# Expert-routing stage: scratch buffers moved onto idle memory and the parked score tiles double-buffered

A Trainium2 kernel in raw Bass, reviewed for correctness before it was run.

## The reference

~~~python
import jax
import jax.numpy as jnp
from jax import lax
import numpy as np
D_MODEL = 1024
BATCH = 1
SEQ = 512
DEPTH = 1
GRID_W = 64
CTX_LEN = 256
D_A = 1024
HEAD_A = 64
N_HEADS_A = D_A // HEAD_A
DECAY_LORA = 64
ICLR_LORA = 64
GATE_LORA = 128
N_DIR = 2
D_B = 512
POOL_WINDOWS = (2, 4, 8, 16)
POOL_GROUP = D_B // len(POOL_WINDOWS)
N_BRANCH = 2
PEER_HEADS = 8
PEER_NKEYS = 128
PEER_EXPERTS = PEER_NKEYS * PEER_NKEYS
PEER_QDIM = 256
PEER_HALF = PEER_QDIM // 2
PEER_TOPK = 16
PEER_BLOCK = 128
RMS_EPS = 1e-6
GN_EPS = 64e-5
L2_EPS = 1e-12
SHIFT_COLS = 3 * D_A + N_DIR * DECAY_LORA + N_DIR * ICLR_LORA + GATE_LORA
IN_COLS = SHIFT_COLS + D_B + N_BRANCH * D_MODEL
kernel_name = 'hybrid_rwkv7_pool_peer_dit_block'
def rms_norm(x, g):
    xf = x.astype(jnp.float32)
    y = xf * lax.rsqrt(jnp.mean(xf * xf, axis=-1, keepdims=True) + RMS_EPS)
    return (y * g.astype(jnp.float32)).astype(x.dtype)
def ada_split(cond, w_mod, b_mod):
    m = jax.nn.silu(cond) @ w_mod + b_mod
    return jnp.split(m, 6, axis=-1)
def token_shift_mix(z, mu):
    prev = jnp.pad(z[:, :-1], ((0, 0), (1, 0), (0, 0)))
    nxt = jnp.pad(z[:, 1:], ((0, 0), (0, 1), (0, 0)))
    return z + mu * (0.5 * (prev + nxt) - z)
def split_heads(t):
    return t.reshape(t.shape[:-1] + (N_HEADS_A, HEAD_A))
def rwkv_prepare(zs, w0, w2, a0, a2, g2, k_k, k_a):
    B, T, _ = zs.shape
    bounds = [int(b) for b in np.cumsum([0, D_A, D_A, D_A, N_DIR * DECAY_LORA, N_DIR * ICLR_LORA, GATE_LORA])]
    r, k, v, wd, ad, gd = [zs[..., bounds[i]:bounds[i + 1]] for i in range(6)]
    wd = wd.reshape(B, T, N_DIR, DECAY_LORA)
    ad = ad.reshape(B, T, N_DIR, ICLR_LORA)
    w_log = -jax.nn.softplus(-(w0 + jnp.einsum('btdl,dlc->btdc', jnp.tanh(wd), w2))) - 0.5
    decay = jnp.exp(-jnp.exp(w_log.astype(jnp.float32)))
    iclr = jax.nn.sigmoid(a0 + jnp.einsum('btdl,dlc->btdc', ad, a2))
    gate = jax.nn.sigmoid(gd) @ g2
    kk = split_heads(k * k_k).astype(jnp.float32)
    kk = kk * lax.rsqrt(jnp.maximum(jnp.sum(kk * kk, axis=-1, keepdims=True), L2_EPS * L2_EPS))
    k_dir = k[:, :, None, :] * (1.0 + (iclr - 1.0) * k_a)
    return dict(r=split_heads(r), k_dir=split_heads(k_dir), v=split_heads(v), kk=kk,
                decay=split_heads(decay), iclr=split_heads(iclr), gate=gate)
def both_directions(t, per_dir):
    f, b = (t[:, :, 0], t[:, :, 1]) if per_dir else (t, t)
    return jnp.stack([f, b[:, ::-1]], axis=2).astype(jnp.float32).swapaxes(0, 1)
def rwkv_step(S, inp):
    r, w, k, v, a, b = inp
    sa = jnp.einsum('bdhvk,bdhk->bdhv', S, a)
    S = S * w[..., None, :] + sa[..., None] * b[..., None, :] + v[..., None] * k[..., None, :]
    return S, jnp.einsum('bdhvk,bdhk->bdhv', S, r)
def rwkv_scan(S0, prep):
    xs = (both_directions(prep['r'], False),
          both_directions(prep['decay'], True),
          both_directions(prep['k_dir'], True),
          both_directions(prep['v'], False),
          -both_directions(prep['kk'], False),
          both_directions(prep['kk'][:, :, None] * prep['iclr'], True))
    S, ys = lax.scan(rwkv_step, S0, xs)
    ys = ys.swapaxes(0, 1)
    return S, ys[:, :, 0] + ys[:, ::-1, 1]
def rwkv_readout(y, prep, r_k, ln_w, ln_b, w_a_out):
    dt = prep['gate'].dtype
    mu = jnp.mean(y, axis=-1, keepdims=True)
    var = jnp.mean(jnp.square(y - mu), axis=-1, keepdims=True)
    yn = ((y - mu) * lax.rsqrt(var + GN_EPS)).reshape(y.shape[:2] + (D_A,))
    yn = yn * ln_w.astype(jnp.float32) + ln_b.astype(jnp.float32)
    k_b = jnp.mean(prep['k_dir'], axis=2)
    bonus = jnp.sum(prep['r'] * k_b * split_heads(r_k), axis=-1, keepdims=True) * prep['v']
    out = (yn.astype(dt) + bonus.reshape(y.shape[:2] + (D_A,))) * prep['gate']
    return out @ w_a_out
def box_mean_grid(u, window, rows):
    B, T, C = u.shape
    g = u.astype(jnp.float32).reshape(B, rows, GRID_W, C)
    P = jnp.pad(jnp.cumsum(jnp.cumsum(g, axis=1), axis=2), ((0, 0), (1, 0), (1, 0), (0, 0)))
    half = window // 2
    ri = jnp.arange(rows)
    ci = jnp.arange(GRID_W)
    r0, r1 = jnp.clip(ri - half, 0, rows), jnp.clip(ri + half, 0, rows)
    c0, c1 = jnp.clip(ci - half, 0, GRID_W), jnp.clip(ci + half, 0, GRID_W)
    corner = lambda ra, ca: jnp.take(jnp.take(P, ra, axis=1), ca, axis=2)
    s = corner(r1, c1) - corner(r0, c1) - corner(r1, c0) + corner(r0, c0)
    cnt = ((r1 - r0)[:, None] * (c1 - c0)[None, :]).astype(jnp.float32)[None, :, :, None]
    return (s / cnt).reshape(B, T, C).astype(u.dtype) - u
def window_mean_seq(u, window):
    T = u.shape[1]
    P = jnp.pad(jnp.cumsum(u.astype(jnp.float32), axis=1), ((0, 0), (1, 0), (0, 0)))
    t = jnp.arange(T)
    lo, hi = jnp.clip(t - window // 2, 0, T), jnp.clip(t + window // 2, 0, T)
    s = jnp.take(P, hi, axis=1) - jnp.take(P, lo, axis=1)
    return (s / (hi - lo).astype(jnp.float32)[None, :, None]).astype(u.dtype) - u
def pool_branch(u, mean_fn, w_pool, pool_scale, w_b_out):
    outs = [jnp.einsum('btc,cd->btd', mean_fn(u[..., j * POOL_GROUP:(j + 1) * POOL_GROUP], win), w_pool[j])
            for j, win in enumerate(POOL_WINDOWS)]
    return (jnp.concatenate(outs, axis=-1) * pool_scale) @ w_b_out
def merge_branches(z, ya, mean_fn, b_gate, w_pool, pool_scale, w_b_out, w_o):
    yb = pool_branch(z[..., SHIFT_COLS:SHIFT_COLS + D_B], mean_fn, w_pool, pool_scale, w_b_out)
    gates = jax.nn.sigmoid(z[..., SHIFT_COLS + D_B:] + b_gate)
    m = gates[..., :D_MODEL] * ya + gates[..., D_MODEL:] * yb
    return m @ w_o
def peer_ffn(h, w_q, sub_keys, u_emb, v_emb):
    B, T, D = h.shape
    hb = h.reshape(-1, PEER_BLOCK, D)
    def block(xb):
        n = xb.shape[0]
        q = (xb @ w_q).reshape(n, PEER_HEADS, 2, PEER_HALF)
        s = jnp.einsum('nhpq,hpkq->nhpk', q, sub_keys)
        sv, si = lax.top_k(s, PEER_TOPK)
        cand = sv[:, :, 0, :, None] + sv[:, :, 1, None, :]
        cand_idx = si[:, :, 0, :, None] * PEER_NKEYS + si[:, :, 1, None, :]
        cs, ci = lax.top_k(cand.reshape(n, PEER_HEADS, PEER_TOPK * PEER_TOPK), PEER_TOPK)
        idx = jnp.take_along_axis(cand_idx.reshape(n, PEER_HEADS, -1), ci, axis=-1)
        gate = jax.nn.softmax(cs.astype(jnp.float32), axis=-1).astype(xb.dtype)
        ue = jnp.take(u_emb, idx, axis=0)
        act = jax.nn.gelu(jnp.einsum('nhed,nd->nhe', ue, xb), approximate=False)
        ve = jnp.take(v_emb, idx, axis=0)
        return jnp.einsum('nhe,nhed->nd', gate * act, ve)
    return lax.map(block, hb).reshape(B, T, D)
def setup_inputs(seed: int = 0) -> dict:
    key = jax.random.key(seed)
    ks = list(jax.random.split(key, 32))
    L, D = DEPTH, D_MODEL
    def nrm(i, shape, scale):
        return jax.random.normal(ks[i], shape, jnp.float32) * scale
    return {
        'x': nrm(0, (BATCH, SEQ, D), 1.0),
        'c': nrm(1, (BATCH, D), 1.0),
        'ctx': nrm(2, (BATCH, CTX_LEN, D), 1.0),
        'c_ctx': nrm(3, (D,), 1.0),
        'w_mod': nrm(4, (L, D, 6 * D), 0.5 * D ** -0.5),
        'b_mod': nrm(5, (L, 6 * D), 0.02),
        'g_pre_mix': 1.0 + nrm(6, (L, D), 0.05),
        'g_post_mix': 1.0 + nrm(7, (L, D), 0.05),
        'g_pre_ffn': 1.0 + nrm(8, (L, D), 0.05),
        'g_post_ffn': 1.0 + nrm(9, (L, D), 0.05),
        'w_in': nrm(10, (L, D, IN_COLS), D ** -0.5),
        'b_gate': nrm(11, (L, N_BRANCH * D), 0.02),
        'mu_shift': jax.random.uniform(ks[12], (L, SHIFT_COLS), jnp.float32),
        'w0': jax.random.uniform(ks[13], (L, N_DIR, D_A), jnp.float32, -6.0, -1.0),
        'w2': nrm(14, (L, N_DIR, DECAY_LORA, D_A), 0.1 * DECAY_LORA ** -0.5),
        'a0': nrm(15, (L, N_DIR, D_A), 0.1),
        'a2': nrm(16, (L, N_DIR, ICLR_LORA, D_A), 0.1 * ICLR_LORA ** -0.5),
        'g2': nrm(17, (L, GATE_LORA, D_A), GATE_LORA ** -0.5),
        'k_k': 0.85 + nrm(18, (L, D_A), 0.05),
        'k_a': 1.0 + nrm(19, (L, D_A), 0.05),
        'r_k': nrm(20, (L, D_A), 0.1),
        'ln_x_w': 1.0 + nrm(21, (L, D_A), 0.05),
        'ln_x_b': nrm(22, (L, D_A), 0.02),
        'w_a_out': nrm(23, (L, D_A, D), D_A ** -0.5),
        'w_pool': nrm(24, (L, len(POOL_WINDOWS), POOL_GROUP, POOL_GROUP), POOL_GROUP ** -0.5),
        'pool_scale': 1.0 + nrm(25, (L, D_B), 0.05),
        'w_b_out': nrm(26, (L, D_B, D), D_B ** -0.5),
        'w_o': nrm(27, (L, D, D), D ** -0.5),
        'peer_wq': nrm(28, (L, D, PEER_HEADS * PEER_QDIM), D ** -0.5),
        'peer_keys': nrm(29, (L, PEER_HEADS, 2, PEER_NKEYS, PEER_HALF), PEER_HALF ** -0.5),
        'peer_u': nrm(30, (L, PEER_EXPERTS, D), D ** -0.5),
        'peer_v': nrm(31, (L, PEER_EXPERTS, D), D ** -0.5),
    }
def reference(x, c, ctx, c_ctx, w_mod, b_mod, g_pre_mix, g_post_mix, g_pre_ffn, g_post_ffn,
              w_in, b_gate, mu_shift, w0, w2, a0, a2, g2, k_k, k_a, r_k, ln_x_w, ln_x_b,
              w_a_out, w_pool, pool_scale, w_b_out, w_o, peer_wq, peer_keys, peer_u, peer_v):
    rows = x.shape[1] // GRID_W
    grid_mean = lambda u, win: box_mean_grid(u, win, rows)
    state0 = jnp.zeros((x.shape[0], N_DIR, N_HEADS_A, HEAD_A, HEAD_A), jnp.float32)
    for l in range(DEPTH):
        last = l == DEPTH - 1
        sh1, sc1, gt1, sh2, sc2, gt2 = [t[:, None, :] for t in ada_split(c, w_mod[l], b_mod[l])]
        csh1, csc1, cgt1, csh2, csc2, cgt2 = ada_split(c_ctx, w_mod[l], b_mod[l])
        hx = rms_norm(x, g_pre_mix[l]) * (1.0 + sc1) + sh1
        hc = rms_norm(ctx, g_pre_mix[l]) * (1.0 + csc1) + csh1
        zx = hx @ w_in[l]
        zc = hc @ (w_in[l][:, :SHIFT_COLS] if last else w_in[l])
        rw = (w0[l], w2[l], a0[l], a2[l], g2[l], k_k[l], k_a[l])
        prep_c = rwkv_prepare(token_shift_mix(zc[..., :SHIFT_COLS], mu_shift[l]), *rw)
        prep_x = rwkv_prepare(token_shift_mix(zx[..., :SHIFT_COLS], mu_shift[l]), *rw)
        state_ctx, yc = rwkv_scan(state0, prep_c)
        _, yx = rwkv_scan(state_ctx, prep_x)
        ro = (r_k[l], ln_x_w[l], ln_x_b[l], w_a_out[l])
        ya_x = rwkv_readout(yx, prep_x, *ro)
        mix_x = merge_branches(zx, ya_x, grid_mean, b_gate[l], w_pool[l], pool_scale[l], w_b_out[l], w_o[l])
        x = x + gt1 * rms_norm(mix_x, g_post_mix[l])
        hx2 = rms_norm(x, g_pre_ffn[l]) * (1.0 + sc2) + sh2
        x = x + gt2 * rms_norm(peer_ffn(hx2, peer_wq[l], peer_keys[l], peer_u[l], peer_v[l]), g_post_ffn[l])
        if not last:
            ya_c = rwkv_readout(yc, prep_c, *ro)
            mix_c = merge_branches(zc, ya_c, window_mean_seq, b_gate[l], w_pool[l], pool_scale[l], w_b_out[l], w_o[l])
            ctx = ctx + cgt1 * rms_norm(mix_c, g_post_mix[l])
            hc2 = rms_norm(ctx, g_pre_ffn[l]) * (1.0 + csc2) + csh2
            ctx = ctx + cgt2 * rms_norm(peer_ffn(hc2, peer_wq[l], peer_keys[l], peer_u[l], peer_v[l]), g_post_ffn[l])
    return x
_drawn_inputs = setup_inputs
def setup_inputs(seed=0):
    import zlib
    import numpy as np
    out = dict(_drawn_inputs(seed))
    spreads = {}
    factors = {'g_post_ffn': 3.79, 'b_gate': 3.617, 'w2': 5.135, 'ln_x_b': 3.492}
    for name, (base, spread) in spreads.items():
        noise = np.random.default_rng([zlib.crc32(name.encode()), seed]).standard_normal(out[name].shape)
        drawn = base * np.exp(spread * noise) if base else spread * noise
        out[name] = jnp.asarray(drawn.astype(out[name].dtype))
    for name, factor in factors.items():
        out[name] = (out[name] * factor).astype(out[name].dtype)
    return out
~~~

## The kernel before

This version passed the check below.

Parts that the change does not touch are left out, as marked.

~~~python
import itertools
import numpy as np
import concourse.bass as bass
from concourse import mybir
from contextlib import ExitStack
FP32 = mybir.dt.float32
F32R = mybir.dt.float32r
U32 = mybir.dt.uint32
ALU = mybir.AluOpType
ACT = mybir.ActivationFunctionType
AX = mybir.AxisListType
P = 128
D = 1024
KT = D // P
SEQ, CTX = 512, 256
T = CTX + SEQ
TT = SEQ // P
XT = T // P
HEAD = 64
NPAIR = D // P
NDIR = 2
CHUNK = 64
NC = T // CHUNK
CC = CTX // CHUNK
NE = NDIR * NC // 2
XN = NE * 2 * CHUNK
HB = 32
MODG = 12
GRID_W = 64
ROWS = SEQ // GRID_W
WINDOWS = (2, 4, 8, 16)
NEXP = 16384
HEADS, TOPK, NKEYS = 8, 16, 128
SCR = ICR = 4
SLOTS = HEADS * TOPK
RMS_EPS, GN_EPS, L2_EPS2 = 1e-6, 64e-5, 1e-24
DECAY_C = float(np.exp(-0.5))
GV_C, GV_CCTX, GV_BMOD = 0, 8, 16
GV_GPM, GV_GPOM, GV_GPF, GV_GPOF = 64, 72, 80, 88
GV_MUL, GV_BG, GV_PS, GV_N = 96, 99, 115, 119
PV_MU, PV_W0, PV_KK, PV_KA, PV_RK, PV_LNW, PV_LNB, PV_N = 0, 3, 7, 8, 9, 10, 11, 12
RC_R = 0
RC_A = RC_R + NDIR * SEQ
RC_K = RC_A + NDIR * T
RC_B = RC_K + NDIR * T
RC_V = RC_B + NDIR * T
RC_EC = RC_V + NDIR * T
RC_BO = RC_EC + NDIR * NC
RC_GA = RC_BO + SEQ
RC_N = RC_GA + SEQ
# ... lines 51 to 67 left out
def build(nc, x, ctx_in, c_in, gvec_in, wmod, wrow_in, wlora_in, wpair_in, pvec_in, lora_in, wz_in, wpool_in,
          invcnt_in, wb_in, wa_in, wo_in, wq_in, keys_in, uv_in, out):
    record = nc.dram_tensor("pair_record", (NPAIR, P, RC_N), FP32, kind="Internal").ap()
    x_dram = nc.dram_tensor("x_dram", (NPAIR, P, XN), FP32, kind="Internal").ap()
    ga_dram, gb_dram = (nc.dram_tensor(n, (NPAIR, P, SEQ), FP32, kind="Internal").ap() for n in ("ga_dram", "gb_dram"))
    yb_dram = nc.dram_tensor("yb_dram", (NPAIR, P, SEQ), FP32, kind="Internal").ap()
    rows_dram = nc.dram_tensor("rows_dram", (4, D), FP32, kind="Internal").ap()
    x2_dram, h2_dram = (nc.dram_tensor(n, (TT, P, D), FP32, kind="Internal").ap() for n in ("x2_dram", "h2_dram"))
    scores_dram = nc.dram_tensor("scores_dram", (TT - 1, P, 2 * HEADS * NKEYS), FP32, kind="Internal").ap()
# ... lines 77 to 81 left out
    with top:
        def sb(stack, name, shape, dt=FP32):
            return stack.enter_context(nc.sbuf_tensor(name, shape, dt))
        def sem(stack, name):
# ... lines 86 to 88 left out
            stage_sems[stack].append(nc.alloc_semaphore(name=name))
            return stage_sems[stack][-1]
        bank = [top.enter_context(nc.psum_tensor(f"bank{i}", [P, 512], FP32)) for i in range(8)]
# ... lines 92 to 124 left out
def front(nc, sb, sem, g):
    gv, mod, ident, blk, bank = (g[k] for k in ("gv", "mod", "ident", "blk", "bank"))
    hc_hi, hc_lo, hx_hi, hx_lo = (g[k] for k in ("hc_hi", "hc_lo", "hx_hi", "hx_lo"))
    NB, CG = 4, 4
    GW = P // CG
    with ExitStack() as st:
# ... lines 131 to 146 left out
        BY_ACT = (0, 1, 2)
        BY_DVE = (3, 4, 5)
# ... lines 149 to 151 left out
        with nc.Block() as block:
# ... lines 153 to 205 left out
            def _(dve):
# ... lines 207 to 222 left out
                def ready(b):
                    C = slice(2 * b, 2 * b + 2)
# ... lines 225 to 305 left out
def project(nc, sb, sem, g):
    gv, ident, blk, bank, record, rows_dram = (g[k] for k in ("gv", "ident", "blk", "bank", "record", "rows_dram"))
    tokens = ((g["hc_hi"], g["hc_lo"]), (g["hx_hi"], g["hx_lo"]))
    NM, MR = 4 * KT, 3
    ORDER = (1, 0, 2)
    NT = 3 + 3 * NPAIR
    HMU, OMU, HW, HKA, OKA, HRK, KK = 0, 3, 6, 10, 11, 12, 13
    SEG = ((0, CTX), (CTX, SEQ))
    with ExitStack() as st:
# ... lines 315 to 353 left out
        FIELDS = {"r": (RC_R, RC_A), "a": (RC_A, RC_K), "kb": (RC_K, RC_V), "v": (RC_V, RC_EC),
# ... lines 355 to 382 left out
        SCALED = list(itertools.accumulate([len(segs(n)) for n in range(NT)], initial=0))
        SHIFTED = list(itertools.accumulate([2 * len(segs(n)) - 1 for n in range(NT)], initial=0))
        with nc.Block() as block:
            @block.sync
            def _(sp):
# ... lines 388 to 400 left out
                def stored(f, j):
                    a, b = FIELDS[f]
                    sp.dma_start(record[j, :, a:b], rec[:, a:b]).then_inc(s_st[f], 16)
                def row_weights(m):
                    if m >= NM:
# ... lines 406 to 417 left out
                for j in range(NPAIR + 1):
# ... lines 419 to 425 left out
                    if j < NPAIR:
                        sp.wait_ge(s_gc, j + 1)
                        stored("g", j)
                    if j + 2 < NPAIR:
# ... lines 430 to 454 left out
                for f in FIELDS:
                    sp.wait_ge(s_st[f], 16 * NPAIR)
            @block.gpsimd
            def _(pool):
                pool.memset(ex[:, :, :, 0:1], 1.0).then_inc(s_c, 1)
                pool.memset(hc[:, :], -0.5 * DECAY_C).then_inc(s_c, 1)
                pool.memset(cm[:, :, :], 1.0).then_inc(s_c, 1)
                pool.wait_ge(s_c, 3)
                pool.memset(cm[:, :, 0:1], 0.0).then_inc(s_c, 1)
            @block.scalar
            def _(act):
                def high(n):
# ... lines 467 to 469 left out
                    if n >= 2:
                        act.wait_ge(s_z, n - 1)
                    act.activation(wh[:, n % 2, :, :], wraw[:, n % 3, :, :], ACT.Copy).then_inc(s_hi, 1)
                def scaled(n):
                    act.wait_ge(s_z, n + 1)
# ... lines 475 to 488 left out
                def decays(j):
# ... lines 490 to 495 left out
                    for d in range(NDIR):
                        act.wait_ge(s_lt, 4 * j + 2 * d + 2)
                        act.activation(dl[:, d, :], dl[:, d, :], ACT.Identity, bias=hc[:, 0:1], scale=-0.5 * DECAY_C).then_inc(s_af, 1)
                def rnorm(j):
                    act.wait_ge(s_mx, 2 * j + 2)
# ... lines 501 to 503 left out
                def gate(j):
                    act.wait_ge(s_g, j + 1)
                    if j:
                        act.wait_ge(s_st["g"], 16 * j)
                    act.activation(ga, bank[6][:, :], ACT.Copy).then_inc(s_gc, 1)
                def rates(j):
                    act.wait_ge(s_l1, j + 1)
# ... lines 511 to 533 left out
                H, L = slice(64, P), slice(0, 64)
# ... lines 535 to 543 left out
                for j in range(NPAIR):
# ... lines 545 to 556 left out
                    if j:
                        act.wait_ge(s_bo, j)
                        act.wait_ge(s_st["v"], 16 * j)
                    scaled(3 * j + 5)
                    high(3 * j + 7)
# ... lines 562 to 567 left out
            def _(dve):
                ch = Chain(dve, s_ch)
                def low(n):
                    if n >= NT:
                        return
                    dve.wait_ge(s_hi, n + 1)
                    dve.tensor_tensor(wl[:, n % 2, :, :], wraw[:, n % 3, :, :], wh[:, n % 2, :, :].bitcast(FP32),
                                      ALU.subtract).then_inc(s_lo, 1)
                def shift(n):
                    z, (half, _) = target(n), shift_cols(n)
# ... lines 578 to 619 left out
                def queries(j):
                    if j:
                        dve.wait_ge(s_st["r"], 16 * j)
                    r = chunks(zs[:, j % 2, 0, CTX:T])
                    for d in range(NDIR):
# ... lines 625 to 627 left out
                def keys_out(j):
                    if j:
                        dve.wait_ge(s_st["kb"], 16 * j)
                    for d in range(NDIR):
                        dve.wait_ge(s_ex, 4 * j + 2 * d + 2)
                        dve.tensor_tensor(rk[:, d, :, :, :], pairs(kf[:, d, :]), pairs(ei[:, d, :]), ALU.mult).then_inc(s_k, 1)
                def bonus(j):
                    dve.wait_ge(s_bm, j + 1)
                    if j:
                        dve.wait_ge(s_st["o"], 16 * j)
                    dve.tensor_tensor(bo, bank[7][:, :], vd[:, 0, CTX:T], ALU.mult).then_inc(s_bo, 1)
                    dve.tensor_copy(ecr, ex[:, :, :, CHUNK]).then_inc(s_ec, 1)
                def removal(j):
                    dve.wait_ge(s_u, j + 1)
                    if j:
                        dve.wait_ge(s_st["a"], 16 * j)
                    for d in range(NDIR):
                        for i, (C, view) in enumerate(parts(d)):
                            ins = dve.scalar_tensor_tensor(ra[:, d, C, :], view(uk), -1.0, ex[:, d, C, 0:CHUNK], ALU.mult, ALU.mult)
                            ins.then_inc(s_a, 1) if i + 1 == len(parts(d)) else ch(ins)
                def addition(j):
# ... lines 649 to 652 left out
                    if j:
                        dve.wait_ge(s_st["kb"], 16 * j)
                    for d in range(NDIR):
                        dve.wait_ge(s_t, 3 * j + 1 + 2 * d)
# ... lines 657 to 726 left out
            def _(pe):
                def product(n):
                    pe.wait_ge(s_lo, n + 1)
                    if n >= 2:
                        pe.wait_ge(s_zs, n - 1)
# ... lines 732 to 736 left out
                def lora(j, i, done):
                    for d in range(NDIR):
                        R = slice(64 * d, 64 * d + 64)
# ... lines 740 to 747 left out
                for j in range(NPAIR):
# ... lines 749 to 767 left out
                    pe.wait_ge(s_mx, 2 * j + 2)
                    pe.wait_ge(s_gc, j + 1)
                    if j:
                        pe.wait_ge(s_bo, j)
# ... lines 772 to 776 left out
def pools(nc, sb, sem, g):
    gv, bank, hx_hi, hx_lo, yb_dram = (g[k] for k in ("gv", "bank", "hx_hi", "hx_lo", "yb_dram"))
    NW = len(WINDOWS)
    PAD = max(WINDOWS) // 2
    PR, PC = ROWS + 2 * PAD, GRID_W + 2 * PAD
    ORDER = tuple(reversed(range(NW)))
    with ExitStack() as st:
# ... lines 784 to 807 left out
        with nc.Block() as block:
            @block.sync
            def _(sp):
                for i, q in enumerate(ORDER):
                    if i >= 2:
                        sp.wait_ge(s_hi, i - 1)
                        sp.wait_ge(s_lo, i - 1)
                    sp.dma_start(wz[:, i % 2, :, :], g["wz_in"][q].rearrange("p (k n) -> p k n", k=KT)).then_inc(s_w[i % 2], 16)
                    if i == 1:
                        sp.dma_start(wp[:, :, :], g["wpool_in"]).then_inc(s_wp, 16)
                        sp.dma_start(icn[:, :, :], g["invcnt_in"].unsqueeze(0).broadcast_to((P, NW, SEQ))).then_inc(s_ic, 16)
                        sp.dma_start(wb[:, :, :, :], g["wb_in"]).then_inc(s_wb, 16)
                for j in range(NPAIR):
# ... lines 821 to 830 left out
            def _(act):
                def high(i):
                    act.wait_ge(s_w[i % 2], 16 * (i // 2) + 16)
                    if i >= 2:
                        act.wait_ge(s_z, i - 1)
                    act.activation(wzh[:, i % 2, :, :], wz[:, i % 2, :, :], ACT.Copy).then_inc(s_hi, 1)
                def taken(i):
                    act.wait_ge(s_z, i + 1)
# ... lines 839 to 874 left out
            def _(dve):
                ch = Chain(dve, s_cp)
                def low(i):
                    dve.wait_ge(s_hi, i + 1)
                    dve.tensor_tensor(wzl[:, i % 2, :, :], wz[:, i % 2, :, :], wzh[:, i % 2, :, :].bitcast(FP32),
                                      ALU.subtract).then_inc(s_lo, 1)
                def out_low(j):
                    dve.wait_ge(s_bh, j + 1)
                    dve.tensor_tensor(wbl[:, j % 4, :, :], wb[:, j, :, :], wbh[:, j % 4, :, :].bitcast(FP32),
                                      ALU.subtract).then_inc(s_bl, 1)
                def pooled(i):
# ... lines 886 to 889 left out
                    R, C = slice(PAD, PAD + ROWS), slice(PAD, PAD + GRID_W)
# ... lines 891 to 904 left out
                    if i == 0:
                        dve.wait_ge(s_ic, 16)
                    if i >= 2:
                        dve.wait_ge(s_pp, i - 1)
# ... lines 909 to 927 left out
            def _(pe):
# ... lines 929 to 943 left out
                for i in range(NW):
                    pe.wait_ge(s_lo, i + 1)
                    if i >= 2:
                        pe.wait_ge(s_zc, i - 1)
# ... lines 948 to 964 left out
def invert(nc, sb, sem, g):
    ident, bank, record, x_dram, gv, hx_hi, hx_lo, yb_dram, ga_dram, gb_dram = (g[k] for k in (
        "ident", "bank", "record", "x_dram", "gv", "hx_hi", "hx_lo", "yb_dram", "ga_dram", "gb_dram"))
    NG = 4
    NU = NG * NE * 2
    NW = len(WINDOWS)
    NZ = 4 * NPAIR
    KH = KT // 2
    ZB = (3, 7)
    with ExitStack() as st:
# ... lines 975 to 1006 left out
        PARTS = ((0, 0, 8, 0), (1, 0, 8, 1), (2, 8, 4, 0), (6, 8, 4, 1))
        with nc.Block() as block:
# ... lines 1009 to 1223 left out
            def _(pe):
                def gate(m):
# ... lines 1226 to 1229 left out
                    for k in range(KH):
                        K = h * KH + k
                        mm = split_mm(pe, bank[ZB[t % 2]][:, :], wzh[:, m % 2, k, :], wzl[:, m % 2, k, :], hx_hi[:, K, :], hx_lo[:, K, :],
                                      K == 0, K == KT - 1)
                    mm.then_inc(s_gp, 1)
                def products(b, i):
                    j = NG * b + i
                    pe.wait_ge(s_ab[j % 2], 32 * (j // 2) + 32)
                    for r in (0, 2):
# ... lines 1239 to 1241 left out
                        for x in range(n):
                            cp, d = divmod(e0 + x, 2)
                            for p in range(2):
                                for h, c in enumerate((c0, c1)):
                                    R = slice(64 * h, 64 * h + 64)
# ... lines 1247 to 1335 left out
def scan(nc, sb, sem, g):
    ident, bank, o_hi, o_lo, record, x_dram = (g[k] for k in ("ident", "bank", "o_hi", "o_lo", "record", "x_dram"))
    XC = NC - CC
    NL = NE * XC // NC
    NS = NC - 2
    with ExitStack() as st:
# ... lines 1342 to 1372 left out
        HALF = (slice(0, 64), slice(64, P))
        TC = (0, 2, 4, 6, 7, 8, 9, 11, 13, 15, 17, 19, 21)
        MG = ((3, 4), (2, 3))
        NR = 4
        NA = 12
        state = lambda c: nn[:, 0, :, :] if c == 1 else hs[:, c, :, :]
        with nc.Block() as block:
            @block.sync
            def _(sp):
# ... lines 1382 to 1384 left out
                sp.dma_start(kb[:, :, :, :, :], keys(0)).then_inc(s_lk, 16)
                sp.dma_start(la, field(0, RC_A)).then_inc(s_la, 16)
                sp.dma_start(lv, field(0, RC_V)).then_inc(s_lv, 16)
                sp.dma_start(lr[0], queries(0)).then_inc(s_lr[0], 16)
                sp.dma_start(ec[:, 0, :, :], record[0, :, RC_EC:RC_BO].rearrange("p (d c) -> p d c", d=NDIR)).then_inc(s_le[0], 16)
                sp.dma_start(xs[:, :, :, :], x_dram[0].rearrange("p (e h t) -> p e h t", e=NE, h=2)).then_inc(s_x, 16)
                for j in range(1, NPAIR + 1):
                    if j < NPAIR:
# ... lines 1393 to 1403 left out
                        if j:
                            sp.wait_ge(s_t, 12 * j)
                        sp.dma_start(la, field(j, RC_A)).then_inc(s_la, 16)
                        if j >= 2:
                            sp.wait_ge(s_gc, 8 * (j - 1))
                        sp.dma_start(lr[j % 2], queries(j)).then_inc(s_lr[j % 2], 16)
                        if j:
                            sp.wait_ge(s_pw, 6 * j)
                        sp.dma_start(xs[:, :, :, :], x_dram[j].rearrange("p (e h t) -> p e h t", e=NE, h=2)).then_inc(s_x, 16)
                    if j:
                        if j >= 2:
# ... lines 1415 to 1417 left out
                    if j == 1:
                        for b in range(2):
# ... lines 1420 to 1422 left out
                            sp.dma_start(g["gr"][:, b, 1, :], g["gb_dram"][b]).then_inc(g["s_g"][b], 16)
                            sp.dma_start(g["xt"][:, b, :], g["x"][0, b * P:(b + 1) * P, :]).then_inc(g["s_x"][b], 16)
                sp.wait_ge(s_ol, NPAIR)
                for b in range(2):
                    sp.wait_ge(g["s_wa"][b], 16)
                    sp.wait_ge(g["s_wo"][b], 16)
                    sp.wait_ge(g["s_g"][b], 32)
                    sp.wait_ge(g["s_x"][b], 16)
            @block.gpsimd
            def _(pool):
# ... lines 1433 to 1542 left out
            def _(dve):
# ... lines 1544 to 1560 left out
                def middle(j):
# ... lines 1562 to 1567 left out
                    for r in range(2):
                        c0 = CC + 4 * r
                        for p in range(2):
# ... lines 1571 to 1574 left out
                            for d in range(NDIR):
                                own = lr[j % 2][:, d, 4 * r + p:4 * r + 4:2, :]
                                dve.tensor_tensor(gg[:, p, 2 * r:2 * r + 2, d, :], src[:, :, d, HEAD:], own[:, :, ::-1] if d else own,
                                                  ALU.add).then_inc(s_gc, 1)
                def step(j, c):
                    dve.wait_ge(s_h, NS * j + c)
# ... lines 1581 to 1639 left out
            def _(pe):
                pe.wait_ge(s_c, 10)
                def products(j, n):
                    if n == 0:
                        pe.wait_ge(s_lk, 16 * j + 16)
                        pe.wait_ge(s_la, 16 * j + 16)
                        if j:
                            pe.wait_ge(s_nc, 4 * j)
# ... lines 1648 to 1672 left out
                def turn(j, n):
                    if n == 0:
                        pe.wait_ge(s_lv, 16 * j + 16)
                    if n == 3:
                        pe.wait_ge(s_la, 16 * j + 16)
                    if n == 6:
                        pe.wait_ge(s_kp, 2 * j + 2)
# ... lines 1680 to 1683 left out
                    elif j:
                        pe.wait_ge(s_mc, 6 * j)
                        pe.wait_ge(s_gc, 8 * j)
                        pe.wait_ge(s_pwc, 12 * j)
                        pe.wait_ge(s_pa1, 4 * j)
# ... lines 1689 to 1698 left out
                    mm.then_inc(s_t, 1)
                def own(j, r):
                    if r < 2:
                        pe.wait_ge(s_am, NA * j + NA)
# ... lines 1703 to 1712 left out
                def weighted(j, r):
                    pe.wait_ge(s_kvc, 3 * j + r // 2 + 1)
                    if r == 0:
                        pe.wait_ge(s_x, 16 * j + 16)
                    if r >= 3:
                        pe.wait_ge(s_pwc, 12 * j + 2 * (r - 2))
# ... lines 1719 to 1756 left out
                def carried(j, r):
                    if r:
                        pe.wait_ge(s_mc, 6 * j + 3)
                        pe.wait_ge(s_gc, 8 * j + 2)
                    else:
                        pe.wait_ge(s_pwc, 12 * j + 12)
# ... lines 1763 to 1796 left out
                def from_states(j):
                    pe.wait_ge(s_hs, NS * j + NS)
                    pe.wait_ge(s_gc, 8 * j + 8)
                    for cp in range(XC // 2):
                        for d in range(NDIR):
# ... lines 1802 to 1818 left out
                def turned(j):
                    pe.wait_ge(s_yn, j + 1)
                    if j < NPAIR - 1:
                        pe.wait_ge(s_mc, 6 * (j + 1) + 4)
                        pe.wait_ge(s_gc, 8 * (j + 1) + 4)
                    for cp in range(XC // 2):
                        mm = pe.transpose(bank[4][:, P * cp:P * cp + P], y[:, 2 * cp:2 * cp + 2, :].rearrange("p a v -> p (a v)"),
# ... lines 1826 to 1871 left out
def mix(nc, st, sb, sem, g):
# ... lines 1873 to 1898 left out
    with nc.Block() as block:
        @block.sync
        def _(sp):
            sp.dma_start(bc[:, :, :], rows_dram[0:3, :].unsqueeze(0).broadcast_to((P, 3, D))).then_inc(s_bc, 16)
            sp.dma_start(gt2b[:, :], rows_dram[3:4, :].broadcast_to((P, D))).then_inc(s_bc, 16)
            for j in range(NPAIR):
# ... lines 1905 to 1915 left out
                if j + 2 < NPAIR:
# ... lines 1917 to 1919 left out
                    sp.dma_start(gr[:, j % 2, 1, :], gb_dram[j + 2]).then_inc(s_g[j % 2], 16)
            sp.dma_start(wor[:, :, :].rearrange("p a (h k) -> p (a h) k", k=NKEYS), g["keys_in"]).then_inc(s_keys, 16)
            for t in range(TT):
                sp.wait_ge(s_x2, t + 1)
# ... lines 1924 to 1926 left out
                if t + 2 < TT:
                    sp.wait_ge(s_xs[t % 2], 16 * (t // 2) + 16)
                    sp.dma_start(xt[:, t % 2, :], g["x"][0, (t + 2) * P:(t + 3) * P, :]).then_inc(s_x[t % 2], 16)
            for b in range(2):
                sp.wait_ge(s_xs[b], 8 * TT)
# ... lines 1932 to 1937 left out
        def _(act):
# ... lines 1939 to 1965 left out
            for t in range(TT):
# ... lines 1967 to 1984 left out
                act.wait_ge(s_sq, 3 * t + 2)
                act.activation(junk, xt[:, t % 2, :], ACT.Square, accum_out=rs[:, t, 2:3]).then_inc(s_sq, 1)
                act.wait_ge(s_v, 2 * t + 2)
                act.activation(rs[:, t, 2:3], rs[:, t, 2:3], ACT.Sqrt).then_inc(s_std, 1)
            turned(TT - 1)
        @block.vector
        def _(dve):
# ... lines 1992 to 2030 left out
            for t in range(TT):
# ... lines 2032 to 2043 left out
                dve.wait_ge(s_hx, 2 * t + 2)
                dve.wait_ge(s_x[t % 2], 16 * (t // 2) + 16)
                dve.tensor_tensor(xt[:, t % 2, :], xt[:, t % 2, :], hn[:, t % 2, :], ALU.add).then_inc(s_x2, 1)
                if t:
# ... lines 2048 to 2060 left out
        def _(pe):
# ... lines 2062 to 2102 left out
            for t in range(TT):
                for n in range(2):
                    if t >= 2:
                        pe.wait_ge(s_hx, 2 * (t - 2) + n + 1)
                    C = slice(512 * n, 512 * n + 512)
# ... lines 2108 to 2116 left out
class Router:
    NEG = -3.0e38
# ... lines 2119 to 2165 left out
        ch(dve.tensor_copy(self.mx[:, :], cs[:, 0:1]))
        return dve.tensor_scalar(cs, cs, self.mx[:, 0:1], None, ALU.subtract)
    def exp(self, act, s):
        return act.activation(self.pe[:, s % ICR, :], self.cs[:, s % 2, :], ACT.Exp)
    def gates(self, dve, ch, s):
        ch(dve.tensor_reduce(self.sm[:, :], self.pe[:, s % ICR, :], AX.X, ALU.add))
        ch(dve.reciprocal(self.rsm[:, :], self.sm[:, :]))
        ch(dve.tensor_scalar(self.pe[:, s % ICR, :], self.pe[:, s % ICR, :], self.rsm[:, 0:1], None, ALU.mult))
def peer(nc, st, sb, sem, g):
    bank, ident, h2h, h2l, wr, wor, gr, xt, gt2b, x2_dram, h2_dram, scores_dram = (g[k] for k in (
        "bank", "ident", "o_hi", "o_lo", "wraw", "wor", "gr", "xt", "gt2b", "x2_dram", "h2_dram", "scores_dram"))
    s_wq, s_keys = g["s_wq"], g["s_keys"]
    kt = wor[:, :, :].rearrange("p a (h k) -> p (a h) k", k=NKEYS)
    hc = gr[:, :, :, :].rearrange("p r a t -> p r (a t)")
    xr = xt[:, 0, :]
    res = xt[:, 1, :]
    RING, MORE = 12, 4
    GR = 4
    NQ = TOPK // GR
    NS = TT * HEADS
    PARTS = [[GR] * NQ] * (NS - 1) + [[GR, GR, GR, GR // 2, GR // 4, GR // 4]]
    START = list(itertools.accumulate([m for p in PARTS for m in p], initial=0))
    own = ExitStack()
    rt, ic = g["rt"], g["ic"]
    wh = sb(own, "wqh", [P, 2, KT, P], F32R)
    wl = sb(own, "wql", [P, 2, KT, P], F32R)
    qt_ = sb(own, "qt_", [P, 2, SEQ])
    later = sb(own, "later", [P, TT - 1, 2 * NKEYS])
    uv = sb(own, "uv", [P, RING, 2 * D])
    gc = sb(own, "gc_", [P, 2, GR])
    dg = sb(own, "dg", [P, 2, GR, P])
    junk = sb(own, "junk", [P, D])
    sqs = qt_[:, 0, :]
    dt = sb(own, "dt_", [P, TOPK])
    ge = sb(own, "ge", [P, TOPK])
    rs = sb(own, "rs3", [P, 4])
    own.close()
    g["route"].close()
    g["split"].close()
    uvx = sb(st, "uvx", [P, MORE, 2 * D])
    su = [sem(st, f"row{k}_landed") for k in range(RING + MORE)]
    (s_hi, s_lo, s_q, s_qc, s_s, s_sc, s_la, s_st, s_bt, s_ic, s_x, s_e, s_ch, s_ud, s_ge, s_gc, s_dg, s_vd, s_hc0, s_hc1,
     s_xr, s_ssq, s_v, s_std, s_hx, s_res, s_out) = (sem(st, n) for n in (
         "wq_hi", "wq_lo", "q_product", "q_copied", "scores", "scores_taken", "later_copied", "scores_stored",
         "best_found", "numbers_set", "gates_shifted", "gates_exp", "dve_chain_p", "u_used", "gelu_done",
         "coefficients", "diagonal_made", "v_used", "h2_loaded0", "h2_loaded1", "x2_loaded", "peer_squares", "peer_ms",
         "peer_std", "peer_taken", "result_made", "out_stored"))
    s_hc = (s_hc0, s_hc1)
    s_sl = [sem(st, f"scores_loaded{k}") for k in range(SCR)]
    acc = lambda t, n: bank[(0, 6)[t % 2] + n]
    outv = g["out"].rearrange("o (t p) d -> (o t) p d", p=P)
    row_slot = [i % RING if i < SLOTS else i % (RING + MORE) for i in range(TT * SLOTS)]
    row_use = [row_slot[:i + 1].count(c) for i, c in enumerate(row_slot)]
    row_prev = [max([p for p in range(i) if row_slot[p] == row_slot[i]], default=-1) for i in range(TT * SLOTS)]
    def ring(i):
        c = row_slot[i]
        return uv[:, c, :] if c < RING else uvx[:, c - RING, :]
    def stored(sp, t):
        sp.wait_ge(s_res, t + 1)
        if t + 1 < TT:
            sp.dma_start(outv[t], res).then_inc(s_out, 16)
            sp.dma_start(xr, x2_dram[t + 1]).then_inc(s_xr, 16)
        else:
            sp.dma_start(outv[t][:, 0:512], res[:, 0:512]).then_inc(s_out, 16)
            sp.wait_ge(s_res, TT + 1)
            sp.dma_start(outv[t][:, 512:D], res[:, 512:D]).then_inc(s_out, 16)
    with nc.Block() as block:
        @block.gpsimd
        def _(pool):
            for i in range(TT * SLOTS):
                s, k = divmod(i, TOPK)
                if k == 0:
                    pool.wait_ge(s_ic, s + 1)
                if i == SLOTS:
                    pool.wait_ge(s_q, 2 * HEADS)
                if row_prev[i] >= 0:
                    pool.wait_ge(s_vd, row_prev[i] + 1)
                pool.indirect_dma_start(ring(i), None, g["uv_in"], bass.IndirectOffsetOnAxis(
                    ap=ic[:, s % ICR, k:k + 1], axis=0)).then_inc(su[row_slot[i]], 16)
        @block.sync
        def _(sp):
            for t in range(2):
                sp.dma_start(hc[:, t, :], h2_dram[t]).then_inc(s_hc[t], 16)
            sp.dma_start(xr, x2_dram[0]).then_inc(s_xr, 16)
            def weights(h):
                for b in range(2):
                    sp.wait_ge(s_hi, 2 * h - 1 + b)
                    sp.wait_ge(s_lo, 2 * h - 1 + b)
                    sp.dma_start(wr[:, b, :, :], g["wq_in"][2 * h + b].rearrange("p (k n) -> p k n", k=KT)).then_inc(s_wq[b], 16)
            weights(1)
            for h in range(HEADS):
                if h + 2 < HEADS:
                    weights(h + 2)
                sp.wait_ge(s_la, h + 1)
                sp.dma_start(scores_dram[:, :, h * 2 * NKEYS:(h + 1) * 2 * NKEYS].rearrange("t p n -> p t n"),
                             later[:, :, :]).then_inc(s_st, 16)
            sp.wait_ge(s_st, 16 * HEADS)
            for s in range(HEADS, NS):
                t, h = divmod(s, HEADS)
                sp.wait_ge(s_bt, s - SCR + 1)
                sp.dma_start(rt.sc[:, s % SCR, :, :], scores_dram[t - 1, :, h * 2 * NKEYS:(h + 1) * 2 * NKEYS].rearrange(
                    "p (a k) -> p a k", a=2)).then_inc(s_sl[s % SCR], 16)
                if h == HEADS - 2:
                    stored(sp, t - 1)
                    if t + 1 < TT:
                        sp.dma_start(hc[:, (t + 1) % 2, :], h2_dram[t + 1]).then_inc(s_hc[(t + 1) % 2], 16)
            stored(sp, TT - 1)
            sp.wait_ge(s_out, 16 * TT + 16)
        @block.scalar
        def _(act):
            def high(h, b):
                act.wait_ge(s_wq[b], 16 * h + 16)
                if h:
                    act.wait_ge(s_q, 2 * h - 1 + b)
                act.activation(wh[:, b, :, :], wr[:, b, :, :], ACT.Copy).then_inc(s_hi, 1)
            def query(h, b):
                act.wait_ge(s_q, 2 * h + b + 1)
                if h:
                    act.wait_ge(s_s, 2 * h)
                act.activation(qt_[:, b, :], bank[2 + b][:, :], ACT.Copy).then_inc(s_qc, 1)
                if h + 1 < HEADS:
                    high(h + 1, b)
            def score(h):
                act.wait_ge(s_s, 2 * h + 1)
                if h >= SCR:
                    act.wait_ge(s_bt, h - SCR + 1)
                act.activation(rt.sc[:, h % SCR, :, :], bank[4][:, 0:256].rearrange("p (a k) -> p a k", a=2), ACT.Copy).then_inc(s_sc, 1)
                if h:
                    act.wait_ge(s_st, 16 * h)
                act.activation(later[:, 0, :], bank[4][:, 256:512], ACT.Copy).then_inc(s_sc, 1)
                act.wait_ge(s_s, 2 * h + 2)
                act.wait_ge(s_sc, 2 * h + 2)
                act.activation(later[:, 1:3, :].rearrange("p t n -> p (t n)"), bank[5][:, :], ACT.Copy).then_inc(s_la, 1)
            def exp(s):
                act.wait_ge(s_x, s + 1)
                rt.exp(act, s).then_inc(s_e, 1)
            def gelu(n):
                k0, m = START[n] % TOPK, START[n + 1] - START[n]
                act.wait_ge(s_ud, START[n + 1])
                if n >= NQ:
                    act.wait_ge(s_gc, n - NQ + 1)
                act.activation(ge[:, k0:k0 + m], dt[:, k0:k0 + m], ACT.Gelu).then_inc(s_ge, 1)
                act.wait_ge(s_gc, n + 1)
                if n >= 2:
                    act.wait_ge(s_vd, START[n - 1])
                for k in range(m):
                    act.activation(dg[:, n % 2, k, :], ident[:, :], ACT.Copy, scale=gc[:, n % 2, k:k + 1]).then_inc(s_dg, 1)
            def squares(t):
                act.wait_ge(s_vd, SLOTS * (t + 1))
                act.wait_ge(s_s, 2 * HEADS)
                if t:
                    act.wait_ge(s_v, t)
                for n in range(2):
                    if t or n:
                        act.wait_ge(s_ssq, 2 * t + n)
                    act.activation(sqs, acc(t, n)[:, :], ACT.Square, accum_out=rs[:, n:n + 1]).then_inc(s_ssq, 1)
            def root(t):
                act.wait_ge(s_v, t + 1)
                act.activation(rs[:, 2:3], rs[:, 2:3], ACT.Sqrt).then_inc(s_std, 1)
            high(0, 0)
# ... lines 2326 to 2351 left out
        def _(dve):
            ch = Chain(dve, s_ch)
            def low(h, b):
                dve.wait_ge(s_hi, 2 * h + b + 1)
                if h:
                    dve.wait_ge(s_q, 2 * h - 1 + b)
                dve.tensor_tensor(wl[:, b, :, :], wr[:, b, :, :], wh[:, b, :, :].bitcast(FP32), ALU.subtract).then_inc(s_lo, 1)
            def best(s):
                if s < HEADS:
                    dve.wait_ge(s_sc, 2 * s + 1)
                else:
                    dve.wait_ge(s_sl[s % SCR], 16 * ((s - HEADS) // SCR + 1))
                rt.best(dve, ch, s)
                dve.sem_inc(s_bt, 1)
            def pairs(s):
                if s >= 2:
                    dve.wait_ge(s_e, s - 1)
                rt.pairs(dve, ch, s)
            def numbers(s):
                if s >= ICR:
                    dve.wait_ge(s_vd, TOPK * (s - ICR + 1))
                rt.numbers(dve, ch, ic[:, s % ICR, :]).then_inc(s_ic, 1)
                rt.shifted(dve, ch, s).then_inc(s_x, 1)
            def gates(s):
                dve.wait_ge(s_e, s + 1)
                rt.gates(dve, ch, s)
            def dots(s, q):
                t, h = divmod(s, HEADS)
                if h == 0 and q == 0:
                    dve.wait_ge(s_hc[t % 2], 16 * (t // 2 + 1))
                n = NQ * s + q
                k0, m = START[n] % TOPK, PARTS[s][q]
                for k in range(k0, k0 + m):
                    i = TOPK * s + k
                    dve.wait_ge(su[row_slot[i]], 16 * row_use[i])
                    if i:
                        dve.wait_ge(s_ud, i)
                    dve.scalar_tensor_tensor(junk[:, :], ring(i)[:, 0:D], 1.0, hc[:, t % 2, :], ALU.mult, ALU.mult,
                                             accum_out=dt[:, k:k + 1]).then_inc(s_ud, 1)
                dve.wait_ge(s_ge, n + 1)
                if n >= 2:
                    dve.wait_ge(s_dg, START[n - 1])
                dve.tensor_tensor(gc[:, n % 2, 0:m], ge[:, k0:k0 + m], rt.pe[:, s % ICR, k0:k0 + m],
                                  ALU.mult).then_inc(s_gc, 1)
            def mean(t):
                dve.wait_ge(s_ssq, 2 * t + 2)
                ch(dve.tensor_tensor(rs[:, 0:1], rs[:, 0:1], rs[:, 1:2], ALU.add))
                dve.tensor_scalar(rs[:, 2:3], rs[:, 0:1], 1.0 / D, RMS_EPS, ALU.mult, ALU.add).then_inc(s_v, 1)
            def result(t):
                dve.wait_ge(s_std, t + 1)
                ch(dve.reciprocal(rs[:, 3:4], rs[:, 2:3]))
                if t:
                    dve.wait_ge(s_out, 16 * t)
                for n in range(2):
                    C = slice(512 * n, 512 * n + 512)
                    dve.scalar_tensor_tensor(res[:, C], acc(t, n)[:, :], rs[:, 3:4], gt2b[:, C], ALU.mult, ALU.mult).then_inc(s_hx, 1)
                    if t == TT - 1:
                        dve.wait_ge(s_hx, 2 * t + n + 1)
                        dve.wait_ge(s_xr, 16 * t + 16)
                        dve.tensor_tensor(res[:, C], res[:, C], xr[:, C], ALU.add).then_inc(s_res, 1)
                if t < TT - 1:
                    dve.wait_ge(s_hx, 2 * t + 2)
                    dve.wait_ge(s_xr, 16 * t + 16)
                    dve.tensor_tensor(res, res, xr, ALU.add).then_inc(s_res, 1)
            for b in range(2):
                low(0, b)
# ... lines 2418 to 2452 left out
        def _(pe):
            def query(h, b, ks=range(KT)):
                if 0 in ks:
                    pe.wait_ge(s_lo, 2 * h + b + 1)
                    if h:
                        pe.wait_ge(s_qc, 2 * h - 1 + b)
                for k in ks:
                    mm = split_mm(pe, bank[2 + b][:, :], wh[:, b, k, :], wl[:, b, k, :], h2h[:, k, :], h2l[:, k, :],
                                  k == 0, k == KT - 1)
                if KT - 1 in ks:
                    mm.then_inc(s_q, 1)
            def score(h):
                if h == 0:
                    pe.wait_ge(s_keys, 16)
                pe.wait_ge(s_qc, 2 * h + 2)
                if h:
                    pe.wait_ge(s_sc, 2 * h)
                    pe.wait_ge(s_la, h)
                for t in range(TT):
                    for b in range(2):
# ... lines 2473 to 2475 left out
                    if t % 2:
                        mm.then_inc(s_s, 1)
            for h in range(3):
                query(h, 0)
                query(h, 1)
                score(h)
            for s in range(NS):
# ... lines 2483 to 2485 left out
                for q in range(len(PARTS[s])):
                    n = NQ * s + q
                    for k in range(PARTS[s][q]):
                        i = START[n] + k
                        pe.wait_ge(s_dg, i + 1)
                        for c in range(2):
                            mm = pe.matmul(acc(t, c)[:, :], dg[:, n % 2, k, :], ring(i)[:, D + 512 * c:D + 512 * c + 512],
                                           start=h == 0 and q == 0 and k == 0, stop=h == HEADS - 1 and i % SLOTS == SLOTS - 1)
                        mm.then_inc(s_vd, 1)
                    if q == 0 and 1 <= s and s + 2 < HEADS:
                        score(s + 2)
# ... lines 2497 to 2541 left out
def kernel(**inputs):
# ... lines 2543 to 2546 left out
    for name, a in _pack(inputs).items():
        a = np.ascontiguousarray(a)
        arrays["in_" + name] = a
        args[name] = nc.dram_tensor("in_" + name, a.shape, mybir.dt.from_np(a.dtype), kind="ExternalInput").ap()
    args["out"] = nc.dram_tensor("out_0", (1, SEQ, D), FP32, kind="ExternalOutput").ap()
# ... lines 2552 to 2555 left out
~~~

## The change

The change lets the scalar engine park the next head's scores for the later token tiles without waiting for the previous head's store to DRAM. `later` gets two halves, and each half has its own store semaphore. To pay for the space, the dedicated `junk` tile goes. The elementwise output of the dot products lands in the still unused result tile for the first token tile and in the finished query buffer after that, while the squares scratch moves to the finished raw-weight buffer.

~~~diff
--- before.py
+++ after.py
@@ -2189,25 +2189,25 @@
     rt, ic = g["rt"], g["ic"]
     wh = sb(own, "wqh", [P, 2, KT, P], F32R)
     wl = sb(own, "wql", [P, 2, KT, P], F32R)
     qt_ = sb(own, "qt_", [P, 2, SEQ])
-    later = sb(own, "later", [P, TT - 1, 2 * NKEYS])
+    later = sb(own, "later", [P, 2, TT - 1, 2 * NKEYS])
     uv = sb(own, "uv", [P, RING, 2 * D])
     gc = sb(own, "gc_", [P, 2, GR])
     dg = sb(own, "dg", [P, 2, GR, P])
-    junk = sb(own, "junk", [P, D])
-    sqs = qt_[:, 0, :]
+    sqs = wr[:, 0, 0:4, :].rearrange("p k n -> p (k n)")
     dt = sb(own, "dt_", [P, TOPK])
     ge = sb(own, "ge", [P, TOPK])
     rs = sb(own, "rs3", [P, 4])
     own.close()
     g["route"].close()
     g["split"].close()
     uvx = sb(st, "uvx", [P, MORE, 2 * D])
     su = [sem(st, f"row{k}_landed") for k in range(RING + MORE)]
-    (s_hi, s_lo, s_q, s_qc, s_s, s_sc, s_la, s_st, s_bt, s_ic, s_x, s_e, s_ch, s_ud, s_ge, s_gc, s_dg, s_vd, s_hc0, s_hc1,
+    s_st = [sem(st, f"scores_stored{b}") for b in range(2)]
+    (s_hi, s_lo, s_q, s_qc, s_s, s_sc, s_la, s_bt, s_ic, s_x, s_e, s_ch, s_ud, s_ge, s_gc, s_dg, s_vd, s_hc0, s_hc1,
      s_xr, s_ssq, s_v, s_std, s_hx, s_res, s_out) = (sem(st, n) for n in (
-         "wq_hi", "wq_lo", "q_product", "q_copied", "scores", "scores_taken", "later_copied", "scores_stored",
+         "wq_hi", "wq_lo", "q_product", "q_copied", "scores", "scores_taken", "later_copied",
          "best_found", "numbers_set", "gates_shifted", "gates_exp", "dve_chain_p", "u_used", "gelu_done",
          "coefficients", "diagonal_made", "v_used", "h2_loaded0", "h2_loaded1", "x2_loaded", "peer_squares", "peer_ms",
          "peer_std", "peer_taken", "result_made", "out_stored"))
     s_hc = (s_hc0, s_hc1)
@@ -2257,10 +2257,11 @@
                 if h + 2 < HEADS:
                     weights(h + 2)
                 sp.wait_ge(s_la, h + 1)
                 sp.dma_start(scores_dram[:, :, h * 2 * NKEYS:(h + 1) * 2 * NKEYS].rearrange("t p n -> p t n"),
-                             later[:, :, :]).then_inc(s_st, 16)
-            sp.wait_ge(s_st, 16 * HEADS)
+                             later[:, h % 2, :, :]).then_inc(s_st[h % 2], 16)
+            for b in range(2):
+                sp.wait_ge(s_st[b], 8 * HEADS)
             for s in range(HEADS, NS):
                 t, h = divmod(s, HEADS)
                 sp.wait_ge(s_bt, s - SCR + 1)
                 sp.dma_start(rt.sc[:, s % SCR, :, :], scores_dram[t - 1, :, h * 2 * NKEYS:(h + 1) * 2 * NKEYS].rearrange(
@@ -2289,14 +2290,14 @@
                 act.wait_ge(s_s, 2 * h + 1)
                 if h >= SCR:
                     act.wait_ge(s_bt, h - SCR + 1)
                 act.activation(rt.sc[:, h % SCR, :, :], bank[4][:, 0:256].rearrange("p (a k) -> p a k", a=2), ACT.Copy).then_inc(s_sc, 1)
-                if h:
-                    act.wait_ge(s_st, 16 * h)
-                act.activation(later[:, 0, :], bank[4][:, 256:512], ACT.Copy).then_inc(s_sc, 1)
+                if h >= 2:
+                    act.wait_ge(s_st[h % 2], 16 * (h // 2))
+                act.activation(later[:, h % 2, 0, :], bank[4][:, 256:512], ACT.Copy).then_inc(s_sc, 1)
                 act.wait_ge(s_s, 2 * h + 2)
                 act.wait_ge(s_sc, 2 * h + 2)
-                act.activation(later[:, 1:3, :].rearrange("p t n -> p (t n)"), bank[5][:, :], ACT.Copy).then_inc(s_la, 1)
+                act.activation(later[:, h % 2, 1:3, :].rearrange("p t n -> p (t n)"), bank[5][:, :], ACT.Copy).then_inc(s_la, 1)
             def exp(s):
                 act.wait_ge(s_x, s + 1)
                 rt.exp(act, s).then_inc(s_e, 1)
             def gelu(n):
@@ -2378,16 +2379,19 @@
             def dots(s, q):
                 t, h = divmod(s, HEADS)
                 if h == 0 and q == 0:
                     dve.wait_ge(s_hc[t % 2], 16 * (t // 2 + 1))
+                if s == HEADS and q == 0:
+                    dve.wait_ge(s_s, 2 * HEADS)
+                junk = qt_[:, :, :].rearrange("p a t -> p (a t)") if t else res
                 n = NQ * s + q
                 k0, m = START[n] % TOPK, PARTS[s][q]
                 for k in range(k0, k0 + m):
                     i = TOPK * s + k
                     dve.wait_ge(su[row_slot[i]], 16 * row_use[i])
                     if i:
                         dve.wait_ge(s_ud, i)
-                    dve.scalar_tensor_tensor(junk[:, :], ring(i)[:, 0:D], 1.0, hc[:, t % 2, :], ALU.mult, ALU.mult,
+                    dve.scalar_tensor_tensor(junk, ring(i)[:, 0:D], 1.0, hc[:, t % 2, :], ALU.mult, ALU.mult,
                                              accum_out=dt[:, k:k + 1]).then_inc(s_ud, 1)
                 dve.wait_ge(s_ge, n + 1)
                 if n >= 2:
                     dve.wait_ge(s_dg, START[n - 1])
~~~

## The check

The check is the build for the chip, then a run in the instruction-level simulator with its race detector on. The run must end, and the outputs must be finite and agree with the reference within bounds. The ways it can end:

A. it passes
B. a data race: two accesses to the same memory (SBUF, PSUM or DRAM) that nothing orders, a PSUM bank conflict among them
C. a semaphore race: a wait that different increments can meet, or an increment or clear that is not ordered with a wait and can change what the wait sees
D. deadlock or hang: instructions wait on each other for ever, whether the build finds the cycle, the simulator stops, or the run times out
E. NaN or inf turns up in an output or on the way
F. wrong values: finite, but they differ from the reference by more than the check allows
G. a read of memory that was never written or still holds another tile's data, or an access out of bounds
H. the build refuses the kernel: no space, an operand or instruction that the hardware rules do not allow, or a check of the builder such as low-precision accumulation
I. the chip stops the program with an error

## The review, before the run

**`later` halves and `s_st`.** ACT writes `later[:, h % 2, ...]` and SP stores the same half.
- The store of head h-2 is number (h-2)//2+1 = h//2 on its semaphore. ACT's `act.wait_ge(s_st[h % 2], 16 * (h // 2))` therefore asks for exactly that store: h=2 and h=3 wait for 16, h=6 and h=7 for 48.
- The store of h+2 is issued only after `s_la >= h+3`. That increment comes from an ACT copy made after the wait on store h, so one semaphore never has two DMAs in flight.
- The closing wait is `8 * HEADS` = 64 = 4 stores × 16 per half, which is right. It still precedes every load from `scores_dram`.
- The first ACT copy reaches the store through `s_sc >= 2h+2`, then the second copy, then `s_la`, as before.

**`res` as dot output for t=0.**
- `xt[:, 1, :]` was the mix stage's tile. SP waits `s_xs[b] >= 8 * TT` there before it issues the `hc` load, and DVE waits on `s_hc[0]` before the first dot.
- Successive dots are ordered by `dve.wait_ge(s_ud, i)`.
- `result(0)` writes `res` after this chain: `s_ud` 128, gelu, `s_dg`, PE `s_vd` 128, `squares(0)`, `s_ssq`, `s_v`, `s_std`. The last dot on `res` is therefore complete.
- From s=8 the dots use `qt_`, so the output DMA from `res` meets no dot write.

**`qt_` as dot output for t≥1.**
- ACT writes it in `query`, and PE reads it in `score`.
- `score` increments `s_s` twice per head, so `wait_ge(s_s, 2 * HEADS)` at s=8 means every score read has finished. ACT's writes come earlier through `s_qc`.
- The squares scratch has left `qt_`, so DVE is its only later writer.
- The shape is 2 × 512 = 1024 columns, equal to D.

**Deadlock through the new `s_s` wait.**
- PE issues `score(7)` after the q=0 products of s=5, well before s=8.
- Rows for s=8 need `best(8)`, which needs a reload of `scores_dram`. SP issues that only after all eight stores, hence after `s_s` = 16. The wait adds no new dependency.
- ACT's `s_st` wait is weaker than the old one.

**`sqs` in `wr[:, 0, 0:4, :]`.**
- Its size is 4 × 128 = 512 FP32, matching `acc(t, n)`.
- The last readers are `high(7, 0)` and `low(7, 0)`. `low` raises `s_lo`, PE's `query(7, ·)` waits on that, `score(7)` follows, and `squares` waits `s_s >= 16`. `high` precedes `low` through `s_hi`.
- The last weight DMA into slot 0 was awaited by `high` through `s_wq`. No weights are loaded after head 7.
- Consecutive squares wait on `s_ssq`.

**Least trusted place: overlap of `wr` with `uvx`.**
- `uvx` is allocated after `own`, `route` and `split` are closed, so it lies on freed memory, and rows land there from i=140 on.
- If `wraw` lay under it, the squares would overwrite gathered rows. The earlier version could not have shown this, because `wr` was dead by then.
- The allocation of `wraw` is not shown. `uvx` is 4 × 2048 × 4 = 32 KiB. `o_hi` plus `o_lo`, at KT × 512 × 4 = 16 KiB each, is exactly the same.
- The guard `pool.wait_ge(s_q, 2 * HEADS)` is exactly the end of life of `h2h` and `h2l`. This fits `split` holding only those two.
- `qt_` does not share memory with `uvx`. Its first half was already scratch while `uvx` was live, and a contiguous 32 KiB range touching only its second half would also hit `uv`.

**Space and builder.** `own` changes by +3072 − 4096 bytes per partition, so it shrinks. There is one more semaphore. The semaphore tuple has 26 names on both sides. The new views are contiguous FP32, and all operands start at partition 0.

**Uninitialised reads and numerics.** Both scratch areas are only written; the values used come from `accum_out`. The arithmetic is unchanged.

Chances: A 0.91, B 0.04, C 0.01, D 0.01, E 0.003, F 0.01, G 0.005, H 0.01, I 0.002.

Forecast: A

## The result

The version passed the check. It also gave the right result on a Trainium2 chip.

## Which parts matter

Each of these was run through the same check:

- the change without its part at lines 2261 to 2262 (from `later[:, :, :]).then_inc(s_st, 16)`) of the kernel before: was refused by the build ("AssertionError: in_.size() = 196608, out.size() = 98304 in_.shape = (128, 2, 3, 256), out.shape = (128, 3, 256) /   line 2555, in kernel: build(nc, **args) /   line 124, in build: peer(nc, st, sb, sem, locals())")
- the change without its part at lines 2293 to 2298 (from `if h:`) of the kernel before: was refused by the build ("AssertionError: activation free size mismatch: AP[0] has 768 elements per partition, AP[1] has 256 elements per partition /   line 124, in build: peer(nc, st, sb, sem, locals()) /   line 2275, in peer: @block.scalar")

## Why

**Two halves of `later`.** ACT fills `later[:, h % 2, ...]` and SP stores it with `.then_inc(s_st[h % 2], 16)`. Before refilling a half, ACT runs `act.wait_ge(s_st[h % 2], 16 * (h // 2))`. Heads 2 and 3 ask for 16, 4 and 5 for 32, 6 and 7 for 48. Each value is exactly the store of head h-2 on that half's own semaphore.

The store of head h+2 needs `s_la` of h+3, and the ACT copies behind that come after the wait on store h. One semaphore therefore never has two stores in flight. Four stores per half give 64, which is the `8 * HEADS` that SP waits for before it reloads from `scores_dram`.

A single semaphore for both halves would have been the small slip. The Trainium skill, "DMA: Bandwidth & Descriptors", says that two DMAs in flight on one semaphore can meet a wait with mixed increments (not run here).

**`res` under the dots of t=0.** Mix waits for `s_xs[b]` to reach `8 * TT`, so its stores out of `xt` are over. SP issues the `hc` load after that, and the first dot waits on `s_hc[0]`. `result(0)` writes `res` only after `s_std`, which stands behind all 128 products of the token and hence all 128 dots. From t=1 the dots use `qt_`, so they never meet the output DMA that reads `res`. Keeping `res` for every token would have let a dot overwrite rows still being stored (not run).

**`qt_` under the dots of t≥1.** ACT writes `qt_` for the queries and PE reads it in `score`. Each head raises `s_s` twice, so `dve.wait_ge(s_s, 2 * HEADS)` at s=8 stands behind the last reader. The same order also follows from a longer chain. `best(8)` needs a reload that SP issues after all stores, and the last `s_la` comes after `s_s` reaches 16. No run left the new wait out, so whether it is needed is open.

**`sqs` moved to `wr`.** This move belongs with the one above. Left in `qt_[:, 0, :]`, ACT's squares of token t would share bytes with DVE's dots of token t+1. `dots` itself has no wait on `s_ssq`; `mean(t)` has one, but where DVE calls it is not printed (not run). In `wr[:, 0, 0:4, :]` the last readers are `high(7, 0)` and `low(7, 0)`. They precede the query products and scores that `act.wait_ge(s_s, 2 * HEADS)` covers. The last weight load, that of head 7, has been awaited by `high`.

**Deadlock and space.** PE issues `score(7)` at s=5, before the dots of s=8 that wait for it. ACT's wait on `s_st` is one store weaker than before. `later` grows by 3072 bytes per partition and `junk` frees 4096.

**What the runs decide.** Both runs with a part left out were refused by the build. The old store saw (128, 2, 3, 256) against (128, 3, 256). The old activation saw 768 elements against 256. They show that declaration, fill and store must change together. They say nothing of the semaphore values, since those kernels were never simulated.

The pass and the right result on the chip speak against an overlap of `wr` or `qt_` with live `uvx` rows. They do not show the addresses.

## On a chip

A simulator pass is no proof for a chip, where the 16 DMA engines finish independently of one another, as the Trainium skill, "DMA: Bandwidth & Descriptors", describes. Here each half of `later` has its own semaphore with one store in flight, and the version also gave the right result on a Trainium2 chip. How often it ran there is not shown.

## The review in hindsight

The forecast was right. The deciding step was to count stores per semaphore ("h=2 and h=3 wait for 16, h=6 and h=7 for 48") and to show that the next store on a half cannot be issued before the wait on the previous one has passed. It then followed each borrowed tile from its last old user to its first new one.

It also found that the reload chain already leads from `best(8)` back to `s_s` = 16. It put this under deadlock, and its words "The wait adds no new dependency" also imply that the new DVE wait looks redundant.

One argument is weaker than it reads. The claim that a 32 KiB range touching only the second half of `qt_` "would also hit `uv`" assumes that tiles lie in ascending order of declaration, and the review does not state that assumption. The result did not hang on it, and the review named the `uvx` overlap as the place to trust least.

## What to carry to other kernels

When a store buffer is doubled, give each half its own DMA semaphore and count that the wait before a refill equals the store that last read that half. When scratch is moved onto a tile that is thought idle, list the tile's last writer, last reader and any DMA on it, and find the wait that puts the new user behind all of them. If the tile is used again for its own purpose, as `res` is, find also the wait that puts that use behind the scratch accesses. Check the other scratch views of the same tile too, since a view that was safe alone may meet the new user. A build refusal over mismatched sizes from a partly applied change proves that the sizes must agree; it proves nothing about ordering.
